# A change to a kernel

A Trainium2 kernel in raw Bass. Each change is traced through the code before it is run; then its result is given, and at the end why.

## The inputs

From the reference program:

~~~python
D_MODEL = 1024
BATCH = 1
SEQ = 256
DEPTH = 2
HEAD_DIM = 64
ATT_WIDTH = D_MODEL // 2
ATT_HEADS = ATT_WIDTH // HEAD_DIM
SG_WIDTH = D_MODEL // 4
SG_GROUPS = 4
SG_GROUP_DIM = SG_WIDTH // SG_GROUPS
CONV_WIDTH = D_MODEL // 4
MIX_WIDTH = ATT_WIDTH + SG_WIDTH + CONV_WIDTH
Q_OFF = 0
K_OFF = Q_OFF + ATT_WIDTH
V_OFF = K_OFF + ATT_WIDTH
SGU_OFF = V_OFF + ATT_WIDTH
SGV_OFF = SGU_OFF + SG_WIDTH
CA_OFF = SGV_OFF + SG_WIDTH
CG_OFF = CA_OFF + CONV_WIDTH
IN_COLS = CG_OFF + CONV_WIDTH
MOBA_BLOCK = 256
MOBA_TOPK = 3
Q_CHUNK = 128
SG_CHUNK = 128
CONV_TAPS = 31
ROPE_THETA = 10000.0
N_EXPERTS = 16
N_EXPERT_GROUPS = 4
EXPERTS_PER_GROUP = N_EXPERTS // N_EXPERT_GROUPS
TOP_K = 2
D_EXPERT = D_MODEL // 2
LN_EPS = 1e-5
NEG = -1e30
DEEPNORM_ALPHA = (2.0 * DEPTH) ** 0.25
DEEPNORM_BETA = (8.0 * DEPTH) ** -0.25
kernel_name = "hymba_moba_gmlp_conformer_grouped_moe"
_drawn_inputs = setup_inputs
def setup_inputs(seed: int = 0) -> dict:
    key = jax.random.key(seed)
    ks = jax.random.split(key, 24)
    f32 = jnp.float32
    nrm = lambda k, shape, sc: jax.random.normal(k, shape, f32) * sc
    gain = lambda k, shape: 1.0 + 0.02 * jax.random.normal(k, shape, f32)
    return {
        "x": jax.random.normal(ks[0], (BATCH, SEQ, D_MODEL), f32),
        "ln_in_g": gain(ks[1], (D_MODEL,)),
        "ln_in_b": nrm(ks[2], (D_MODEL,), 0.02),
        "w_in": nrm(ks[3], (DEPTH, D_MODEL, IN_COLS), D_MODEL ** -0.5),
        "w_out": nrm(ks[4], (DEPTH, MIX_WIDTH, D_MODEL), MIX_WIDTH ** -0.5 * DEEPNORM_BETA),
        "sg_ln_g": gain(ks[5], (DEPTH, SG_WIDTH)),
        "sg_ln_b": nrm(ks[6], (DEPTH, SG_WIDTH), 0.02),
        "sg_w": nrm(ks[7], (DEPTH, SG_GROUPS, SG_CHUNK, SG_CHUNK), SG_CHUNK ** -0.5),
        "sg_b": gain(ks[8], (DEPTH, SG_GROUPS, SG_CHUNK)),
        "conv_w": nrm(ks[9], (DEPTH, CONV_TAPS, CONV_WIDTH), CONV_TAPS ** -0.5),
        "conv_b": nrm(ks[10], (DEPTH, CONV_WIDTH), 0.02),
        "conv_ln_g": gain(ks[11], (DEPTH, CONV_WIDTH)),
        "conv_ln_b": nrm(ks[12], (DEPTH, CONV_WIDTH), 0.02),
        "ln_mix_g": gain(ks[13], (DEPTH, D_MODEL)),
        "ln_mix_b": nrm(ks[14], (DEPTH, D_MODEL), 0.02),
        "w_router": nrm(ks[15], (D_MODEL, N_EXPERTS), D_MODEL ** -0.5),
        "router_bias": nrm(ks[16], (N_EXPERTS,), 0.01),
        "w_gate": nrm(ks[17], (DEPTH, N_EXPERTS, D_MODEL, D_EXPERT), D_MODEL ** -0.5),
        "w_up": nrm(ks[18], (DEPTH, N_EXPERTS, D_MODEL, D_EXPERT), D_MODEL ** -0.5),
        "w_down": nrm(ks[19], (DEPTH, N_EXPERTS, D_EXPERT, D_MODEL), D_EXPERT ** -0.5 * DEEPNORM_BETA),
        "ln_ffn_g": gain(ks[20], (DEPTH, D_MODEL)),
        "ln_ffn_b": nrm(ks[21], (DEPTH, D_MODEL), 0.02),
    }
def setup_inputs(seed=0):
    import zlib
    import numpy as np
    out = dict(_drawn_inputs(seed))
    spreads = {}
    factors = {'sg_ln_g': 14.596,
     'sg_ln_b': 17.202,
     'sg_b': 4.627,
     'conv_b': 3.012,
     'conv_ln_g': 4.413,
     'conv_ln_b': 8.0}
    for name, (base, spread) in spreads.items():
        noise = np.random.default_rng([zlib.crc32(name.encode()), seed]).standard_normal(out[name].shape)
        drawn = base * np.exp(spread * noise) if base else spread * noise
        out[name] = __import__('jax').numpy.asarray(drawn.astype(out[name].dtype))
    for name, factor in factors.items():
        out[name] = (out[name] * factor).astype(out[name].dtype)
    return out
~~~

## The kernel

This version passes the check below. Parts that the changes do not touch are left out, as marked.

~~~python
import math
from contextlib import ExitStack
import numpy as np
import concourse.bass as bass
from concourse import mybir
ALU = mybir.AluOpType
ACT = mybir.ActivationFunctionType
AX_X = mybir.AxisListType.X
F32 = mybir.dt.float32
BF16 = mybir.dt.bfloat16
I32 = mybir.dt.int32
F32R = mybir.dt.float32r
P = 128
SEQ = 256
TB = SEQ // P
D = 1024
KC = D // P
DEPTH = 2
HD = 64
HEADS = 8
ATT = HEADS * HD
SG = 256
# ... lines 23 to 27 left out
EXPERTS = 16
EGROUPS = 4
PER_GROUP = EXPERTS // EGROUPS
DE = 512
FC = DE // P
PAIRS = EXPERTS // 2
SLOTS = 64
# ... lines 35 to 39 left out
BANK = 512
UNIT = 4096
RING = 8
SLABS = 5 + 2
# ... lines 44 to 53 stand in the diff
T_COLS = T_MASK + 256
OUT_CHUNKS = [4, 5, 6, 7, 0, 1, 2, 3]
SPLITS = 4
LN_TILES = 4 * TB
COL_NORMS = 2 * DEPTH
def constants():
    t = np.zeros((P, T_COLS), np.float32)
    half = HD // 2
# ... lines 62 to 73 left out
def trunk(nc, x, ln_in_g, ln_in_b, w_in, w_out, sg_ln_g, sg_ln_b, sg_w, sg_b, conv_w, conv_b,
          conv_ln_g, conv_ln_b, ln_mix_g, ln_mix_b, w_router, router_bias, w_gate, w_up, w_down,
          ln_ffn_g, ln_ffn_b, table, out):
    with ExitStack() as ctx:
        def sb(name, shape, dt=F32):
            return ctx.enter_context(nc.sbuf_tensor(name, [P] + shape, dt))
        def sem(name):
            return ctx.enter_context(nc.semaphore(name))
# ... lines 82 to 97 stand in the diff
        ln_par = sb("ln_par", [2, D])
        col_par = sb("col_par", [COL_NORMS, 2, KC])
        sg_ln = sb("sg_ln", [DEPTH, 2, SG])
# ... lines 101 to 119 left out
        row_sum = sb("row_sum", [TB, HEADS])
        row_inv = sb("row_inv", [TB, HEADS])
        gsum = sb("gsum", [3, TB * EGROUPS])
# ... lines 123 to 130 stand in the diff
        conv_sig = area_a[:, 2048:2560].rearrange("p (c t) -> p c t", c=CB)
        by_cos = [area_b[:, i * 1024:i * 1024 + 512] for i in range(2)]
# ... lines 133 to 146 stand in the diff
        orders = area_b[:, 0:3 * P]
        cmp = area_b[:, 2048:2048 + 2 * TB * EXPERTS * PER_GROUP].rearrange("p (i n) -> p i n", i=2)
        rt_e, score, biased, rank, sel = (
            area_b[:, 2304 + 32 * i:2336 + 32 * i].rearrange("p (b e) -> p b e", b=TB) for i in range(5))
        x_hi = nc.alloc_sbuf_tensor_at("x_hi", [P, KC, SEQ], F32R, offset=xT_at)
        x_lo = nc.alloc_sbuf_tensor_at("x_lo", [P, KC, SEQ], F32R, offset=area_b_at)
# ... lines 153 to 158 stand in the diff
        x_in = [sem(f"x_in{b}") for b in range(TB)]
        table_in = sem("table_in")
# ... lines 161 to 165 left out
        landed = [sem(f"landed{i}") for i in range(RING)]
        first_half_in = sem("first_half_in")
        used = sem("used")
# ... lines 169 to 173 left out
        norm_ready = sem("norm_ready")
        h_ready = sem("h_ready")
# ... lines 176 to 178 left out
        tr_pe = sem("tr_pe")
# ... lines 180 to 213 left out
        router_exp = sem("router_exp")
        mask_ready = sem("mask_ready")
# ... lines 216 to 221 stand in the diff
                self.unit0 = unit0
                self.load0 = unit0 if rounds == 1 and name == "main" else 0
                self.used0 = used0
                self.pair0 = pair0
                self.rounds = rounds
                self.used = used_sem
# ... lines 228 to 234 stand in the diff
            m = Pass("main", used, landed, l * LAYER_UNITS + SLABS, l * LAYER_UNITS + SLABS, l * PAIRS, 1)
            m.s = main_sems
            more_used = sem(f"more{l}_used")
            more_landed = [sem(f"more{l}_landed{i}") for i in range(RING)]
            o = Pass("more", more_used, more_landed, l * LAYER_UNITS + SLABS, RING, 0, ROUNDS - 1)
            o.s = moe_sems(f"more{l}")
# ... lines 241 to 243 left out
        def wait_unit(pe, n):
            pe.wait_ge(landed[n % RING], 16 * (n // RING + 1))
# ... lines 246 to 249 left out
        def _(sp):
            for b in range(TB):
                sp.dma_start(h[:, b, :], x[0, b * P:(b + 1) * P, :]).then_inc(x_in[b], 16)
            sp.dma_start(tab[:, :], table[:, 0:T_BEFORE]).then_inc(table_in, 16)
            for i, (src_in, src_mix, src_ffn) in enumerate(((ln_in_g, ln_mix_g, ln_ffn_g), (ln_in_b, ln_mix_b, ln_ffn_b))):
                sp.dma_start(col_par[:, 0, i, :], src_in.rearrange("(p c) -> p c", c=KC)).then_inc(col_par_in, 16)
                sp.dma_start(col_par[:, 1::2, i, :], src_mix.rearrange("l (p c) -> p l c", c=KC)).then_inc(col_par_in, 16)
                sp.dma_start(col_par[:, 2::2, i, :], src_ffn[0:DEPTH - 1].rearrange("l (p c) -> p l c", c=KC))\
                  .then_inc(col_par_in, 16)
            def load_setup():
                sp.dma_start(ln_par[:, 0, :], bcast_row(ln_in_g, D)).then_inc(par_in, 16)
                sp.dma_start(ln_par[:, 1, :], bcast_row(ln_in_b, D)).then_inc(par_in, 16)
                sp.dma_start(taps_rows[0:DEPTH * TAPS, :], conv_w.rearrange("l k c -> (l k) c")).then_inc(setup_in, 16)
                sp.dma_start(taps_rows[DEPTH * TAPS:, :], conv_b).then_inc(setup_in, 16)
                sp.dma_start(sgb_rows, sg_b.rearrange("l g t -> (l g) t")).then_inc(setup_in, 16)
                sp.dma_start(sgw_rows, sg_w.rearrange("l g t s -> t (l g) s")).then_inc(setup_in, 16)
            def load_small():
                sp.dma_start(orders, table[:, T_BEFORE:T_COLS]).then_inc(small_in, 16)
                sp.dma_start(w_rt[:, :, :], w_router.rearrange("(p c) n -> p c n", c=KC)).then_inc(small_in, 16)
                sp.dma_start(r_bias[:, :], bcast_row(router_bias, EXPERTS)).then_inc(small_in, 16)
# ... lines 270 to 274 left out
            def load_slab(l, i, n):
                if n >= RING:
                    sp.wait_ge(used, n - RING + 1)
# ... lines 278 to 280 left out
                else:
                    src = w_out[l].rearrange("(c p) n -> p c n", p=P)[:, :, (i - 5) * BANK:(i - 4) * BANK]
                if n == 0:
                    sp.dma_start(dst[:, :, CV:], src[:, :, CV:]).then_inc(first_half_in, 16)
# ... lines 285 to 296 stand in the diff
                            w = (w_gate, w_up)[u % 2][l].rearrange("e (p c) n -> p e (c n)", c=KC)
                        else:
                            w = w_down[l].rearrange("e (p c) n -> p e (c n)", c=FC)
                        src = w[:, bass.ds(first, 2), half * 2048:(half + 1) * 2048]
                        at = (ps.unit0 + k) % RING
                        sp.dma_start(ring[:, at, :].rearrange("p (e n) -> p e n", e=2), src)\
                          .then_inc(ps.landed[at], 16)
            for l in range(DEPTH):
                main, more = passes[l]
                for i in range(SLABS):
                    load_slab(l, i, l * LAYER_UNITS + i)
                    if l == 0 and i == 0:
# ... lines 309 to 316 stand in the diff
                    sp.wait_ge(used, (l + 1) * LAYER_UNITS)
# ... lines 318 to 324 stand in the diff
                sp.dma_start(out[0, b * P:(b + 1) * P, :], h[:, b, :]).then_inc(out_done, 16)
            sp.wait_ge(out_done, 16 * TB)
        @block.tensor
        def _(pe):
            def setup():
# ... lines 330 to 335 left out
                pe.transpose(bank[3][:, 256:256 + DEPTH * GROUPS], sgb_rows,
                             ident[0:DEPTH * GROUPS, 0:DEPTH * GROUPS]).then_inc(setup_pe, 1)
# ... lines 338 to 345 left out
            def turn(src, b):
                for half in range(2):
# ... lines 348 to 350 left out
                    mm.then_inc(tr_pe, 1)
# ... lines 352 to 354 left out
            def block_slab(n, b, dst):
# ... lines 356 to 360 left out
                if b == TB - 1:
                    mm.then_inc(used, 1)
                return mm
            def product(l, i, b):
# ... lines 365 to 369 left out
                for k, (x, part) in enumerate(((x_hi, 0), (x_hi, 1), (x_lo, 0))):
                    mm = pe.matmul(bank[4 + 2 * b + n][:, :], x[:, k0, b * P:(b + 1) * P], w[:, part, :],
                                   start=k0 == 0 and k == 0, stop=k0 == KC - 1 and k == 2)
                    if k0 == KC - 1 and b == 0 and k == 0:
                        mm.then_inc(used, 1)
                if b == TB - 1:
                    mm.then_inc(chunk_used, 1)
                return mm
# ... lines 378 to 424 stand in the diff
                    nth("hid", j)
                    for c in range(FC):
                        mm = pe.transpose(bank[2][:, c * P:(c + 1) * P], hid[:, c::FC], ident)
                    mm.then_inc(s["hid_t"], 1)
                def down(j):
                    nth("hidT", j)
                    for u in range(2):
                        w = landed_unit(PAIR_UNITS * j + 4 + u).rearrange("p (e c n) -> p e c n", e=2, c=2)
                        for n in range(2):
                            for c in range(2):
                                for e in range(2):
                                    k = 2 * u + c
                                    mm = pe.matmul(bank[5 + n][e * SLOTS:(e + 1) * SLOTS, :],
                                                   hidT[:, k, e * SLOTS:(e + 1) * SLOTS],
                                                   w[:, e, c, n * BANK:(n + 1) * BANK],
                                                   start=k == 0, stop=k == FC - 1)
# ... lines 441 to 480 stand in the diff
            for l in range(DEPTH):
                u0 = l * LAYER_UNITS
                if l:
                    keep_clock(5, KEEP_NORM)
                for b in range(TB):
                    pe.wait_ge(norm_ready, 2 * TB * l + b + 1)
# ... lines 487 to 497 left out
                mm.then_inc(used, 1)
# ... lines 499 to 587 left out
                mm.then_inc(tr_pe, 1)
# ... lines 589 to 596 left out
                for b in range(TB):
                    pe.wait_ge(norm_ready, 2 * TB * l + TB + b + 1)
# ... lines 599 to 615 left out
                pe.matmul(bank[5][:, 32:48], ones_bf[:, :], mask_row[:, 0, :], start=True, stop=False)
                pe.matmul(bank[5][:, 32:48], ones_bf[:, :], mask_row[:, 1, :], start=False, stop=True)\
# ... lines 618 to 632 stand in the diff
                act.wait_ge(h_ready, free_after)
                act.dma_start(ln_par[:, 0, :], bcast_row(gain, D)).then_inc(par_in, 16)
                act.dma_start(ln_par[:, 1, :], bcast_row(shift, D)).then_inc(par_in, 16)
            def scaled_columns(stage, norm, parts):
                for b, half in parts:
                    act.wait_ge(tr_pe, 4 * stage + 2 * b + half + 1)
                    for i in range(4):
                        c = 4 * half + i
                        ins = act.activation(xT[:, c, b * P:(b + 1) * P], bank[2 * b + half][:, i * P:(i + 1) * P],
                                             ACT.Identity, scale=col_par[:, norm, 0, c:c + 1],
                                             bias=col_par[:, norm, 1, c:c + 1])
                    ins.then_inc(tr_act, 1)
            def w_high(l, i):
                n = l * LAYER_UNITS + 5 + i // KC
                if i % KC == 0:
                    act.wait_ge(landed[n % RING], 16 * (n // RING + 1))
# ... lines 649 to 653 left out
            def x_high(l):
                for half in range(2):
                    for b in range(TB):
                        act.wait_ge(tr_pe, 4 * (3 * l + 1) + TB * half + b + 1)
# ... lines 658 to 691 stand in the diff
                scaled_columns(3 * l, 2 * l, [(0, 0), (1, 0)])
                act.wait_ge(used, l * LAYER_UNITS + 1)
# ... lines 694 to 697 left out
                act.activation(mix[:, :, ATT + SG:D], mix[:, :, ATT + SG:D], ACT.Silu).then_inc(conv_out, 1)
                act.wait_ge(used, l * LAYER_UNITS + 4)
                for b in range(TB):
                    act.activation(uv[:, b, :], bank[6 + b][:, :], ACT.Gelu_apprx_tanh).then_inc(gelu_ready, 1)
                for b in range(TB):
                    act.wait_ge(qkT_pe, 4 * l + 2 * b + 1)
                    act.activation(qkT[:, 0, :, b * P:(b + 1) * P],
                                   bank[b][:, :].rearrange("p (c t) -> p c t", c=4), ACT.Copy).then_inc(qkT_act, 1)
                act.wait_ge(v0_pe, l + 1)
                act.activation(v_rows[:, 0, :], bank[4][:, :], ACT.Copy).then_inc(v_ready, 1)
                for qb in range(TB):
                    act.wait_ge(max_ready, TB * l + qb + 1)
                    for hd in range(HEADS):
# ... lines 711 to 715 left out
                        act.activation(dst, src, ACT.Exp, bias=neg_max[:, qb, hd:hd + 1], scale=SCALE,
                                       accum_out=row_sum[:, qb, hd:hd + 1]).then_inc(exp_done, 1)
                act.wait_ge(used, l * LAYER_UNITS + 5)
                act.activation(v_rows[:, 1, :], bank[5][:, :], ACT.Copy).then_inc(v_ready, 1)
                for g in (1, 3, 5):
                    act.wait_ge(probT_pe, 6 * l + g + 1)
                    act.activation(probT[:, g, :], bank[(g + 6) % 8][:, :], ACT.Copy).then_inc(probT_act, 1)
                act.wait_ge(probT_pe, 6 * (l + 1))
                for i in range(SPLITS - 1):
                    w_high(l, i)
                x_high(l)
# ... lines 727 to 746 stand in the diff
            def inverse_deviations(n):
                for _ in range(n):
# ... lines 749 to 762 left out
            def gain_and_shift(b, first):
                pool.wait_ge(norm_ready, first + b + 1)
                pool.wait_ge(par_in, 32 * (first // TB + 1))
                pool.tensor_tensor(h[:, b, :], normal[:, b, :], ln_par[:, 0, :], ALU.mult).then_inc(gain_step, 1)
                products[0] += 1
                pool.wait_ge(gain_step, products[0])
                pool.tensor_tensor(h[:, b, :], h[:, b, :], ln_par[:, 1, :], ALU.add).then_inc(h_ready, 1)
            def rotate(l, i):
                for b in range(TB):
# ... lines 772 to 776 left out
                    pool.tensor_tensor(o[:, :, 1, :], a[:, :, 1, :], s[:, :, 0, :], ALU.add).then_inc(rot_done, 1)
            for l in range(DEPTH):
                for b in range(TB):
                    gain_and_shift(b, 2 * TB * l)
                rotate(l, 0)
                rotate(l, 1)
# ... lines 783 to 792 stand in the diff
        @block.vector
        def _(dve):
# ... lines 795 to 800 left out
            def norm_stats(src, b, width):
                parts = max(1, width // BANK)
# ... lines 803 to 807 left out
            def norm_variance(b, parts):
# ... lines 809 to 811 left out
                dve.tensor_scalar(var_eps[:, i:i + 1], mv[:, b, 1:2], EPS, None, ALU.add).then_inc(ln_var, 1)
                return i
            def norm_apply(i, src, dst, b, gain, shift, signal):
# ... lines 815 to 817 left out
                dve.scalar_tensor_tensor(out=dst, in0=dst, scalar=rstd[:, i:i + 1], in1=shift,
                                         op0=ALU.mult, op1=ALU.add).then_inc(signal, 1)
            def norm_center(i, src, b):
                dve.wait_ge(ln_rstd, i + 1)
                dve.tensor_scalar(normal[:, b, :], src, mv[:, b, 0:1], rstd[:, i:i + 1], ALU.subtract, ALU.mult)\
                   .then_inc(norm_ready, 1)
# ... lines 824 to 827 left out
            def scaled_columns(stage, norm, blocks=range(TB)):
                for b in blocks:
                    dve.wait_ge(tr_pe, 4 * stage + 2 * b + 2)
                    for c in range(4):
                        ins = dve.tensor_scalar(xT[:, 4 + c, b * P:(b + 1) * P], bank[2 * b + 1][:, c * P:(c + 1) * P],
                                                col_par[:, norm, 0, 4 + c:5 + c], col_par[:, norm, 1, 4 + c:5 + c],
                                                ALU.mult, ALU.add)
                    ins.then_inc(tr_dve, 1)
# ... lines 836 to 855 left out
            def residual(l, b, n):
                half = h[:, b, n * BANK:(n + 1) * BANK]
# ... lines 858 to 869 left out
            def routing(l):
# ... lines 871 to 896 left out
                dve.scalar_tensor_tensor(out=chosen, in0=gsum[:, 1, :].unsqueeze(2).to_broadcast([P, TB * EGROUPS, PER_GROUP]),
                                         scalar=1.0, in1=se.rearrange("p (g j) -> p g j", j=PER_GROUP),
                                         op0=ALU.is_lt, op1=ALU.mult).then_inc(mask_ready, 1)
                dve.wait_ge(mask_ready, l + 1)
                step(dve.tensor_tensor(ra, mask_row[:, :, :].rearrange("p b e -> p (b e)"), sc, ALU.mult))
# ... lines 902 to 959 stand in the diff
                x_norm.append(norm_stats(h[:, b, :], b, D))
            for b in range(TB):
                norm_center(x_norm[b], h[:, b, :], b)
            dve.wait_ge(col_par_in, 16 * 6)
            for l in range(DEPTH):
# ... lines 965 to 976 left out
                dve.tensor_tensor(glu[:, :, PAD:PAD + SEQ], bank[4][:, :].rearrange("p (c t) -> p c t", c=CB),
                                  conv_sig, ALU.mult).then_inc(glu_ready, 1)
                dve.wait_ge(glu_ready, l + 1)
                dve.wait_ge(h_ready, 2 * TB * l + TB)
# ... lines 981 to 993 left out
                if l == 0:
                    dve.wait_ge(small_in, 16 * 7)
                    dve.tensor_copy(before_bf[:, :], orders[:, 0:P]).then_inc(casts, 1)
                    dve.tensor_copy(ident_bf[:, :], ident).then_inc(casts, 1)
# ... lines 998 to 1013 left out
                for qb in range(TB):
# ... lines 1015 to 1024 left out
                    dve.tensor_scalar(neg_max[:, qb, :], row_max[:, qb, :], -SCALE, None, ALU.mult).then_inc(max_ready, 1)
# ... lines 1026 to 1048 left out
                for b in range(TB):
                    if b == 0:
                        dve.wait_ge(proj_pe, l + 1)
                    else:
# ... lines 1053 to 1071 stand in the diff
                        norm_center(norm[b], acc[:, b, :], b)
                else:
                    dve.wait_ge(par_in, 32 * (2 * l + 3))
                    layer_norms(lambda b: acc[:, b, :], lambda b: h[:, b, :], ln_par[:, 0, :], ln_par[:, 1, :], D,
                                result_ready)
_ORDER = ["x", "ln_in_g", "ln_in_b", "w_in", "w_out", "sg_ln_g", "sg_ln_b", "sg_w", "sg_b", "conv_w", "conv_b",
          "conv_ln_g", "conv_ln_b", "ln_mix_g", "ln_mix_b", "w_router", "router_bias", "w_gate", "w_up", "w_down",
          "ln_ffn_g", "ln_ffn_b"]
# ... lines 1080 to 1086 stand in the diff
        arrays[f"in_{name}"] = a
        args.append(nc.dram_tensor(f"in_{name}", a.shape, mybir.dt.from_np(a.dtype), kind="ExternalInput").ap())
# ... lines 1089 to 1094 left out
~~~

## The check

Each version is built for the chip and then run in the instruction-level simulator with its race detector on. The run must end, and the outputs must be finite and agree with the reference within bounds. A version can fail by a data race, a semaphore race, a deadlock, NaN or inf, wrong values, a read of memory that it has not written, or a refusal by the build. The simulator fills memory that was never written with NaN and refuses most reads of bytes that still belong to an earlier tile.

## Change 1, to the kernel above

~~~diff
--- before.py
+++ after.py
@@ -44,10 +44,10 @@
 PAIR_UNITS = 6
 LAYER_UNITS = SLABS + PAIR_UNITS * PAIRS
 SLAB_COLS = [2048, 0, 512, 1536, 1024]
-BODY = 4
-TURNS = BODY * PAIR_UNITS // RING
-ITERS = PAIRS // BODY
-assert BODY * PAIR_UNITS % RING == 0
+GROUP = 4
+TURNS = GROUP * PAIR_UNITS // RING
+ITERS = PAIRS // GROUP
+assert GROUP * PAIR_UNITS % RING == 0
 KEEP_START, KEEP_NORM, KEEP_MIX, KEEP_ROUTER, KEEP_SLOTS = 18, 17, 9, 12, 6
 TR_ACT, TR_DVE = TB + 3, TB + 1
 T_COS, T_SIN, T_IOTA, T_TIE, T_ID, T_BEFORE, T_MASK = 0, 64, 128, 192, 208, 336, 464
@@ -82,16 +82,20 @@
         bank = [ctx.enter_context(nc.psum_tensor(f"bank{i}", [P, BANK], F32)) for i in range(8)]
         ring = sb("ring", [RING, UNIT])
         h = sb("h", [TB, D])
-        xT = sb("xT", [KC, SEQ])
+        acc = h
+        mix = sb("mix", [TB, D])
+        mix_at = nc.sbuf_base - 4 * TB * D
+        normal = mix
+        xT_area = sb("xT_area", [KC * SEQ])
+        xT = xT_area[:, :].rearrange("p (c t) -> p c t", c=KC)
         xT_at = nc.sbuf_base - 4 * KC * SEQ
-        mix = sb("mix", [TB, D])
-        normal = mix
-        acc = mix
         area_a = sb("area_a", [3072])
         area_a_at = nc.sbuf_base - 4 * 3072
         area_b = sb("area_b", [3072])
         area_b_at = nc.sbuf_base - 4 * 3072
         uv = sb("uv", [TB, 2 * SG])
+        uv_at = nc.sbuf_base - 4 * TB * 2 * SG
+        piece_area = sb("piece_area", [2 * TB * D - TB * 2 * SG])
         v_rows = mix[:, :, 0:ATT]
         glu = sb("glu", [CB, PAD + SEQ])
         conv = mix[:, 0, 0:CB * SEQ].rearrange("p (c t) -> p c t", c=CB)
@@ -123,8 +127,9 @@
         mask_row = sb("mask_row", [TB, EXPERTS], BF16)
         wsum = sb("wsum", [2, TB])
         fullest = sb("fullest", [DEPTH], I32)
-        slot = sb("slot", [PAIRS, TB, 2])
-        gate = sb("gate", [PAIRS, TB, 2])
+        slot = sb("slot", [TB, EXPERTS])
+        gate = sb("gate", [TB, EXPERTS])
+        slot_gate = sb("slot_gate", [2])
         qk_rows = area_a[:, 0:2048].rearrange("p (b n) -> p b n", b=TB)
         prob0 = area_a[:, 0:1024].rearrange("p (h k) -> p h k", h=HEADS)
         prob1 = area_a[:, 1024:3072].rearrange("p (h k) -> p h k", h=HEADS)
@@ -133,14 +138,11 @@
         by_sin = [area_b[:, i * 1024 + 512:i * 1024 + 1024] for i in range(2)]
         qkT = area_b[:, 0:2048].rearrange("p (i c t) -> p i c t", i=2, c=HEADS // 2)
         probT = area_b[:, :].rearrange("p (g n) -> p g n", g=6)
-        xe = area_a[:, 0:1024].rearrange("p (c s) -> p c s", c=KC)
-        silu = area_a[:, 1024:1536]
-        hid = area_a[:, 1536:2048]
-        hidT = area_a[:, 2048:2560].rearrange("p (c s) -> p c s", c=FC)
-        y = area_b[:, 0:1024]
-        back = [area_b[:, 1024 + 256 * i:1280 + 256 * i].rearrange("p (b t) -> p b t", b=TB) for i in range(2)]
-        pick = area_b[:, 1536:1792].rearrange("p (b s) -> p b s", b=TB)
-        pick_w = area_b[:, 1792:2048].rearrange("p (b s) -> p b s", b=TB)
+        pick_w = area_b[:, 0:256].rearrange("p (b s) -> p b s", b=TB)
+        silu = area_b[:, 512:1024]
+        hid = area_b[:, 1024:1536]
+        hidT = area_b[:, 1536:2048].rearrange("p (c s) -> p c s", c=FC)
+        unread = area_b[:, 2464:2720]
         sgw_rows = area_a[:, 0:1024].rearrange("p (n s) -> p n s", n=DEPTH * GROUPS)
         taps_rows = area_a[0:DEPTH * TAPS + DEPTH, 1024:1280]
         sgb_rows = area_a[0:DEPTH * GROUPS, 1280:1408]
@@ -153,6 +155,13 @@
         w_split = [nc.alloc_sbuf_tensor_at(f"w_split{i}", [P, 2, BANK], F32R,
                                            offset=area_a_at + i * 4096 if i < 3 else area_b_at + 8192)
                    for i in range(SPLITS)]
+        xe = nc.alloc_sbuf_tensor_at("xe", [P, KC, GROUP * P], F32, offset=xT_at)
+        pick = nc.alloc_sbuf_tensor_at("pick", [P, TB, GROUP * P], F32R, offset=area_a_at + 8192)
+        back = nc.alloc_sbuf_tensor_at("back", [P, TB, P], F32R, offset=area_b_at + 1024)
+        n_hi = nc.alloc_sbuf_tensor_at("n_hi", [P, TB, D], F32R, offset=uv_at)
+        n_lo = nc.alloc_sbuf_tensor_at("n_lo", [P, TB, D], F32R, offset=uv_at + 4 * TB * D)
+        y_hi = nc.alloc_sbuf_tensor_at("y_hi", [P, D], F32R, offset=mix_at)
+        y_lo = nc.alloc_sbuf_tensor_at("y_lo", [P, D], F32R, offset=mix_at + 4 * D)
         ident = tab[:, T_ID:T_ID + P]
         iota = tab[:, T_IOTA:T_IOTA + SLOTS]
         tie = tab[:, T_TIE:T_TIE + 16].rearrange("p (i j) -> p i j", i=4)
@@ -216,6 +225,8 @@
         before_pe = sem("before_pe")
         routed = sem("routed")
         acc_init = sem("acc_init")
+        n_hi_ready = sem("n_hi_ready")
+        n_lo_ready = sem("n_lo_ready")
         dve_step = sem("dve_step")
         class Pass:
             def __init__(self, name, used_sem, landed_sems, unit0, used0, pair0, rounds):
@@ -228,7 +239,8 @@
                 self.landed = landed_sems
         def moe_sems(name):
             return {k: sem(f"{name}_{k}") for k in (
-                "pick", "gathered", "pick_t", "xe", "back", "silu", "hid", "hid_t", "hidT", "down_half", "y", "comb", "added", "renumber")}
+                "pick", "pick_w", "gathered", "xe", "pick_t", "back", "slot_gate", "silu", "hid", "hid_t", "hidT",
+                "down_half", "y_hi", "y_lo", "comb", "added", "renumber")}
         main_sems = moe_sems("moe")
         passes = []
         for l in range(DEPTH):
@@ -285,12 +297,12 @@
                     sp.dma_start(dst[:, :, 0:CV], src[:, :, 0:CV]).then_inc(landed[0], 16)
                 else:
                     sp.dma_start(dst, src).then_inc(landed[n % RING], 16)
-            def load_pairs(l, ps, rnd, it):
-                for j in range(BODY):
-                    first = it * (2 * BODY) + 2 * j
+            def load_pairs(l, ps, pairs, rnd, it):
+                for j in range(pairs):
+                    first = it * (2 * GROUP) + 2 * j
                     for u in range(PAIR_UNITS):
                         k = PAIR_UNITS * j + u
-                        turn = rnd * (ITERS * BODY * PAIR_UNITS) + it * (BODY * PAIR_UNITS)
+                        turn = rnd * (ITERS * GROUP * PAIR_UNITS) + it * (GROUP * PAIR_UNITS)
                         sp.wait_ge(ps.used, turn + (ps.used0 + k - RING + 1))
                         half = u // 2 if u < 4 else u - 4
                         if u < 4:
@@ -309,8 +321,7 @@
                         load_setup()
                     if l == 0 and i == 1:
                         load_small()
-                with sp.Fori(0, ITERS) as it:
-                    load_pairs(l, main, 0, it)
+                load_pairs(l, main, PAIRS, 0, 0)
                 sp.wait_ge(routed, l + 1)
                 n = sp.value_load(fullest[0:1, l:l + 1], min_val=0, max_val=SEQ)
                 with sp.If(n > SLOTS):
@@ -318,7 +329,7 @@
                     sp.sem_inc(more.used, RING)
                     with sp.Fori(0, ROUNDS - 1) as rnd:
                         with sp.Fori(0, ITERS) as it:
-                            load_pairs(l, more, rnd, it)
+                            load_pairs(l, more, GROUP, rnd, it)
                     sp.wait_ge(more.used, RING + (ROUNDS - 1) * PAIRS * PAIR_UNITS)
             for b in range(TB):
                 sp.wait_ge(result_ready, b + 1)
@@ -378,47 +389,51 @@
             def rows_slab(n, banks):
                 for b in range(TB):
                     block_slab(n, b, bank[banks[b]])
-            def experts(l, ps, rnd, it):
+            def experts(l, ps, pairs, rnd, it):
                 s = ps.s
-                pairs_before = rnd * PAIRS + it * BODY
+                pairs_before = rnd * PAIRS + it * GROUP
+                groups_before = rnd * ITERS + it
                 def nth(name, j, k=1, per=1):
                     pe.wait_ge(s[name], pairs_before * per + ((ps.pair0 + j) * per + k))
+                def nth_group(name, g, k, per):
+                    pe.wait_ge(s[name], groups_before * per + ((ps.pair0 // GROUP + g) * per + k))
                 def landed_unit(k):
                     at = (ps.unit0 + k) % RING
                     turns = rnd * (ITERS * TURNS * 16) + it * (TURNS * 16)
                     pe.wait_ge(ps.landed[at], turns + 16 * ((ps.load0 + k) // RING + 1))
                     return ring[:, at, :]
-                def gather(j, halves=(0, 1)):
-                    if 0 in halves:
-                        nth("pick", j, 1, 2)
-                    for c in range(4 * halves[0], 4 * halves[-1] + 4):
+                def gather(g, chunks):
+                    for c in chunks:
+                        if c == 0:
+                            nth_group("pick", g, 2, 2)
+                        if c >= 2:
+                            nth_group("xe", g, c - 1, KC)
+                        elif c == 0 and g:
+                            nth("back", GROUP * g - 1)
+                            nth("slot_gate", GROUP * g - 1)
                         for b in range(TB):
-                            mm = pe.matmul(bank[c // 4][:, (c % 4) * P:(c % 4 + 1) * P], h[:, b, c::KC],
-                                           pick[:, b, :], start=b == 0, stop=b == TB - 1)
-                        if c % 4 == 3:
-                            mm.then_inc(s["gathered"], 1)
-                    if 1 not in halves:
-                        return
-                    nth("pick", j, 2, 2)
-                    if j >= 2:
-                        nth("added", j - 2, 3, 4)
-                    elif j == 1:
-                        nth("back", 0)
+                            for part in (n_hi, n_lo):
+                                mm = pe.matmul(bank[c % 2][:, :], part[:, b, c::KC], pick[:, b, :],
+                                               start=b == 0 and part is n_hi, stop=b == TB - 1 and part is n_lo)
+                        mm.then_inc(s["gathered"], 1)
+                def turn_pick(j):
+                    nth("pick_w", j)
                     for b in range(TB):
-                        mm = pe.transpose(bank[7][:, b * P:(b + 1) * P], pick_w[:, b, :], ident)
+                        mm = pe.transpose(bank[j % 2][:, b * P:(b + 1) * P], pick_w[:, b, :], ident)
                     mm.then_inc(s["pick_t"], 1)
                 def gate_up(j):
+                    g, at = j // GROUP, (j % GROUP) * P
                     for u in range(4):
-                        if u % 2 == 0:
-                            if j == 0 and u == 2:
-                                gather(0, (1,))
-                            nth("xe", j, u // 2 + 1, 2)
+                        if j % GROUP == 0 and u == 2:
+                            gather(g, range(4, KC))
                         w = landed_unit(PAIR_UNITS * j + u).rearrange("p (e c n) -> p e c n", e=2, c=4)
                         for c in range(4):
+                            k = 4 * (u // 2) + c
+                            if j % GROUP == 0 and u % 2 == 0:
+                                nth_group("xe", g, k + 1, KC)
                             for e in range(2):
-                                k = 4 * (u // 2) + c
                                 mm = pe.matmul(bank[2 + u % 2][e * SLOTS:(e + 1) * SLOTS, :],
-                                               xe[:, k, e * SLOTS:(e + 1) * SLOTS], w[:, e, c, :],
+                                               xe[:, k, at + e * SLOTS:at + (e + 1) * SLOTS], w[:, e, c, :],
                                                start=k == 0, stop=k == KC - 1)
                         mm.then_inc(ps.used, 1)
                 def turn_hid(j):
@@ -441,40 +456,37 @@
                             if u == 1 and n == 0:
                                 mm.then_inc(s["down_half"], 1)
                         mm.then_inc(ps.used, 1)
-                def combine(j, parts=range(4)):
-                    nth("back", min(j + 1, BODY - 1))
+                def combine(j, parts):
                     for k in parts:
                         n, b = k // 2, k % 2
+                        if k == 0:
+                            nth("back", j)
                         if b == 0:
-                            nth("y", j, n + 1, 2)
-                        if k == 0 and j == BODY - 1:
-                            nth("added", j - 1, 3, 4)
-                        if k == 1 and j:
-                            nth("added", j - 1, 4, 4)
+                            nth("y_lo", j, n + 1, 2)
                         if k >= 2:
                             nth("added", j, k - 1, 4)
-                        mm = pe.matmul(bank[(7, 4)[k % 2]][:, :], back[j % 2][:, b, :],
-                                       y[:, n * BANK:(n + 1) * BANK], start=True, stop=True)
+                        elif j:
+                            nth("added", j - 1, k + 3, 4)
+                        for part in (y_hi, y_lo):
+                            mm = pe.matmul(bank[(7, 4)[k % 2]][:, :], back[:, b, :], part[:, n * BANK:(n + 1) * BANK],
+                                           start=part is y_hi, stop=part is y_lo)
                         mm.then_inc(s["comb"], 1)
-                gather(0, (0,))
-                for j in range(BODY):
+                gather(0, range(0, 4))
+                for j in range(pairs):
                     gate_up(j)
                     if j == 0:
-                        gather(1, (0,))
-                    elif j < BODY - 1:
-                        combine(j - 1)
+                        turn_pick(0)
+                        turn_hid(0)
                     else:
                         combine(j - 1, (0, 1))
-                    turn_hid(j)
-                    if j == 0:
-                        gather(1, (1,))
-                    elif j < BODY - 1:
-                        gather(j + 1)
-                    else:
+                        turn_hid(j)
                         combine(j - 1, (2, 3))
+                        turn_pick(j)
                     down(j)
-                combine(BODY - 1)
-                nth("added", BODY - 1, 4, 4)
+                    if (j + 1) % GROUP == 0 and j + 1 < pairs:
+                        gather((j + 1) // GROUP, range(0, 4))
+                combine(pairs - 1, range(4))
+                nth("added", pairs - 1, 4, 4)
             pe.wait_ge(pool_const, 3)
             keep_clock(5, KEEP_START)
             pe.wait_ge(table_in, 16)
@@ -618,15 +630,15 @@
                   .then_inc(before_pe, 1)
                 keep_clock(7, KEEP_SLOTS)
                 main, more = passes[l]
-                pe.wait_ge(h_ready, 2 * TB * (l + 1))
-                with pe.Fori(0, ITERS) as it:
-                    experts(l, main, 0, it)
+                pe.wait_ge(n_hi_ready, TB * (l + 1))
+                pe.wait_ge(n_lo_ready, TB * (l + 1))
+                experts(l, main, PAIRS, 0, 0)
                 pe.wait_ge(routed, l + 1)
                 n = pe.value_load(fullest[0:1, l:l + 1], min_val=0, max_val=SEQ)
                 with pe.If(n > SLOTS):
                     with pe.Fori(0, ROUNDS - 1) as rnd:
                         with pe.Fori(0, ITERS) as it:
-                            experts(l, more, rnd, it)
+                            experts(l, more, GROUP, rnd, it)
         @block.scalar
         def _(act):
             def next_params(gain, shift, free_after):
@@ -658,34 +670,38 @@
                         act.activation(x_hi[:, 4 * half:4 * half + 4, b * P:(b + 1) * P],
                                        bank[(5 + 2 * b, b)[half]][:, :].rearrange("p (c t) -> p c t", c=4), ACT.Copy)\
                            .then_inc(x_hi_ready, 1)
-            def experts(l, ps, rnd, it):
+            def normal_high(l, b):
+                act.wait_ge(norm_ready, 2 * TB * l + TB + b + 1)
+                act.activation(n_hi[:, b, :], normal[:, b, :], ACT.Copy).then_inc(n_hi_ready, 1)
+            def experts(l, ps, pairs, rnd, it):
                 s = ps.s
-                pairs_before = rnd * PAIRS + it * BODY
+                pairs_before = rnd * PAIRS + it * GROUP
+                groups_before = rnd * ITERS + it
                 units_before = pairs_before * PAIR_UNITS
                 def nth(name, j, k=1, per=1):
                     act.wait_ge(s[name], pairs_before * per + ((ps.pair0 + j) * per + k))
-                def tokens(j):
-                    for half in range(2):
-                        nth("gathered", j, half + 1, 2)
-                        act.activation(xe[:, 4 * half:4 * half + 4, :],
-                                       bank[half][:, :].rearrange("p (c s) -> p c s", c=4), ACT.Copy)\
+                def tokens(g):
+                    for c in range(KC):
+                        act.wait_ge(s["gathered"], groups_before * KC + ((ps.pair0 // GROUP + g) * KC + c + 1))
+                        act.activation(xe[:, c, :], bank[c % 2][:, :], ACT.Identity,
+                                       scale=col_par[:, 2 * l + 1, 0, c:c + 1], bias=col_par[:, 2 * l + 1, 1, c:c + 1])\
                            .then_inc(s["xe"], 1)
+                for j in range(pairs):
+                    if j % GROUP == 0:
+                        tokens(j // GROUP)
+                    act.wait_ge(ps.used, units_before + (ps.used0 + PAIR_UNITS * j + 3))
+                    act.activation(silu, bank[2][:, :], ACT.Silu).then_inc(s["silu"], 1)
                     nth("pick_t", j)
-                    act.activation(back[j % 2], bank[7][:, 0:SEQ].rearrange("p (b t) -> p b t", b=TB), ACT.Copy)\
-                       .then_inc(s["back"], 1)
-                tokens(0)
-                for j in range(BODY):
-                    act.wait_ge(ps.used, units_before + (ps.used0 + PAIR_UNITS * j + 4))
-                    act.activation(silu, bank[2][:, :], ACT.Silu).then_inc(s["silu"], 1)
-                    if j < BODY - 1:
-                        tokens(j + 1)
+                    act.activation(unread, bank[j % 2][:, 0:SEQ], ACT.Copy, accum_out=slot_gate[:, j % 2:j % 2 + 1])\
+                       .then_inc(s["slot_gate"], 1)
+                    nth("slot_gate", j)
                     for n in range(2):
                         if n == 0:
                             nth("down_half", j)
                         else:
                             act.wait_ge(ps.used, units_before + (ps.used0 + PAIR_UNITS * (j + 1)))
-                        act.activation(y[:, n * BANK:(n + 1) * BANK], bank[5 + n][:, :], ACT.Copy)\
-                           .then_inc(s["y"], 1)
+                        act.activation(y_hi[:, n * BANK:(n + 1) * BANK], bank[5 + n][:, :], ACT.Copy,
+                                       scale=slot_gate[:, j % 2:j % 2 + 1]).then_inc(s["y_hi"], 1)
             act.preload_act_table(ACT.Identity)
             act.wait_ge(col_par_in, 16 * 6)
             for l in range(DEPTH):
@@ -727,20 +743,22 @@
                 act.wait_ge(tr_pe, 4 * (3 * l + 2))
                 for i in range(SPLITS - 1, 2 * KC):
                     w_high(l, i)
-                scaled_columns(3 * l + 2, 2 * l + 1, [(0, 0), (0, 1), (1, 0)])
+                scaled_columns(3 * l + 2, 2 * l + 1, [(0, 0), (0, 1)])
+                normal_high(l, 0)
+                scaled_columns(3 * l + 2, 2 * l + 1, [(1, 0)])
+                normal_high(l, 1)
                 act.wait_ge(router_pe, l + 1)
                 act.activation(rt_e[:, :, :], bank[4][:, 0:TB * EXPERTS].rearrange("p (b e) -> p b e", b=TB),
                                ACT.Exp, scale=-1.0).then_inc(router_exp, 1)
                 next_params(ln_ffn_g[l], ln_ffn_b[l], 2 * TB * l + 2 * TB)
                 main, more = passes[l]
-                with act.Fori(0, ITERS) as it:
-                    experts(l, main, 0, it)
+                experts(l, main, PAIRS, 0, 0)
                 act.wait_ge(routed, l + 1)
                 n = act.value_load(fullest[0:1, l:l + 1], min_val=0, max_val=SEQ)
                 with act.If(n > SLOTS):
                     with act.Fori(0, ROUNDS - 1) as rnd:
                         with act.Fori(0, ITERS) as it:
-                            experts(l, more, rnd, it)
+                            experts(l, more, GROUP, rnd, it)
         @block.gpsimd
         def _(pool):
             norms = [0]
@@ -783,10 +801,10 @@
                 inverse_deviations(TB)
                 inverse_deviations(TB)
                 inverse_deviations(TB)
+                pool.wait_ge(norm_ready, 2 * TB * (l + 1))
                 for b in range(TB):
                     gain_and_shift(b, 2 * TB * l + TB)
                 for b in range(TB):
-                    pool.wait_ge(tr_pe, 4 * (3 * l + 2) + 2 * b + 2)
                     pool.wait_ge(h_ready, 2 * TB * l + TB + b + 1)
                     pool.tensor_scalar(acc[:, b, :], h[:, b, :], ALPHA, 1.0, ALU.mult, ALU.mult).then_inc(acc_init, 1)
                 inverse_deviations(TB)
@@ -902,58 +920,73 @@
                 step(dve.tensor_reduce(wsum[:, 0, :], rank[:, :, :], AX_X, ALU.add))
                 step(dve.reciprocal(wsum[:, 1, :], wsum[:, 0, :]))
                 for b in range(TB):
-                    dve.tensor_scalar(gate[:, :, b, :], rank[:, b, :].rearrange("p (i e) -> p i e", e=2),
-                                      wsum[:, 1, b:b + 1], None, ALU.mult)
+                    dve.tensor_scalar(gate[:, b, :], rank[:, b, :], wsum[:, 1, b:b + 1], None, ALU.mult)
                 dve.wait_ge(before_pe, l + 1)
                 for b in range(TB):
-                    dve.scalar_tensor_tensor(out=slot[:, :, b, :],
-                                             in0=bank[5][:, b * 16:(b + 1) * 16].rearrange("p (i e) -> p i e", e=2), scalar=1.0,
-                                             in1=mask_row[:, b, :].rearrange("p (i e) -> p i e", e=2),
-                                             op0=ALU.add, op1=ALU.mult)
+                    dve.scalar_tensor_tensor(out=slot[:, b, :], in0=bank[5][:, b * 16:(b + 1) * 16], scalar=1.0,
+                                             in1=mask_row[:, b, :], op0=ALU.add, op1=ALU.mult)
                 dve.tensor_reduce(fullest[:, l:l + 1], bank[5][:, 32:48], AX_X, ALU.max).then_inc(routed, 1)
                 dve.wait_ge(routed, l + 1)
-            def experts(l, ps, rnd, it):
+            def normal_low(l, b):
+                dve.wait_ge(n_hi_ready, TB * l + b + 1)
+                dve.tensor_tensor(n_lo[:, b, :], normal[:, b, :], n_hi[:, b, :].bitcast(F32), ALU.subtract)\
+                   .then_inc(n_lo_ready, 1)
+            def experts(l, ps, pairs, rnd, it):
                 s = ps.s
-                pairs_before = rnd * PAIRS + it * BODY
+                pairs_before = rnd * PAIRS + it * GROUP
+                groups_before = rnd * ITERS + it
                 units_before = pairs_before * PAIR_UNITS
                 def nth(name, j, k=1, per=1):
                     dve.wait_ge(s[name], pairs_before * per + ((ps.pair0 + j) * per + k))
-                def picks(j):
-                    if j:
-                        nth("pick_t", j - 1)
-                    elif ps.rounds > 1:
+                def picks(g):
+                    if ps.rounds > 1:
                         dve.wait_ge(s["renumber"], rnd + 1)
-                    pair = it * BODY + j
-                    nums = slot[:, bass.ds(pair, 1), :, :].rearrange("p i b e -> p (i b e)")
-                    wts = gate[:, bass.ds(pair, 1), :, :].rearrange("p i b e -> p (i b e)")
-                    p3 = pick.rearrange("p b (e s) -> p (b e) s", e=2)
-                    w3 = pick_w.rearrange("p b (e s) -> p (b e) s", e=2)
-                    dve.tensor_tensor(p3, iota.unsqueeze(1).to_broadcast([P, 4, SLOTS]),
-                                      nums.unsqueeze(2).to_broadcast([P, 4, SLOTS]), ALU.is_equal)\
-                       .then_inc(s["pick"], 1)
-                    nth("pick", j, 1, 2)
-                    dve.tensor_tensor(w3, p3, wts.unsqueeze(2).to_broadcast([P, 4, SLOTS]), ALU.mult)\
-                       .then_inc(s["pick"], 1)
-                def add_back(j, parts=range(4)):
+                    for b in range(TB):
+                        nums = slot[:, b, bass.ds(it * (2 * GROUP) + 2 * GROUP * g, 2 * GROUP)]
+                        dve.tensor_tensor(pick[:, b, :].rearrange("p (e s) -> p e s", s=SLOTS),
+                                          iota.unsqueeze(1).to_broadcast([P, 2 * GROUP, SLOTS]),
+                                          nums.unsqueeze(2).to_broadcast([P, 2 * GROUP, SLOTS]), ALU.is_equal)\
+                           .then_inc(s["pick"], 1)
+                def weighted_picks(j):
+                    g, at = j // GROUP, (j % GROUP) * P
+                    dve.wait_ge(s["pick"], groups_before * TB + ((ps.pair0 // GROUP + g) * TB + TB))
+                    wts = gate[:, :, bass.ds(it * (2 * GROUP) + 2 * j, 2)]
+                    dve.tensor_tensor(pick_w.rearrange("p b (e s) -> p b e s", e=2),
+                                      pick[:, :, at:at + P].bitcast(F32).rearrange("p b (e s) -> p b e s", e=2),
+                                      wts.unsqueeze(3).to_broadcast([P, TB, 2, SLOTS]), ALU.mult).then_inc(s["pick_w"], 1)
+                def add_back(j, parts):
                     for k in parts:
                         n, b = k // 2, k % 2
                         nth("comb", j, k + 1, 4)
                         a = acc[:, b, n * BANK:(n + 1) * BANK]
                         dve.tensor_tensor(a, a, bank[(7, 4)[k % 2]][:, :], ALU.add).then_inc(s["added"], 1)
                 picks(0)
-                for j in range(BODY):
-                    if j < BODY - 1:
-                        picks(j + 1)
+                weighted_picks(0)
+                for j in range(pairs):
                     nth("silu", j)
+                    dve.wait_ge(ps.used, units_before + (ps.used0 + PAIR_UNITS * j + 4))
                     dve.tensor_tensor(hid, silu, bank[3][:, :], ALU.mult).then_inc(s["hid"], 1)
                     if j:
-                        add_back(j - 1, (0, 1) if j == BODY - 1 else range(4))
+                        add_back(j - 1, (0, 1))
                     nth("hid_t", j)
                     dve.tensor_copy(hidT, bank[2][:, :].rearrange("p (c s) -> p c s", c=FC)).then_inc(s["hidT"], 1)
-                    if j == BODY - 1:
+                    if j:
                         add_back(j - 1, (2, 3))
-                add_back(BODY - 1)
-                nth("added", BODY - 1, 4, 4)
+                    nth("pick_t", j)
+                    dve.tensor_scalar(back[:, :, :], bank[j % 2][:, 0:SEQ].rearrange("p (b t) -> p b t", b=TB), 0.0, None,
+                                      ALU.is_gt).then_inc(s["back"], 1)
+                    if j + 1 < pairs:
+                        if (j + 1) % GROUP == 0:
+                            picks((j + 1) // GROUP)
+                        weighted_picks(j + 1)
+                    for n in range(2):
+                        nth("y_hi", j, n + 1, 2)
+                        half = slice(n * BANK, (n + 1) * BANK)
+                        dve.scalar_tensor_tensor(out=y_lo[:, half], in0=bank[5 + n][:, :],
+                                                 scalar=slot_gate[:, j % 2:j % 2 + 1], in1=y_hi[:, half].bitcast(F32),
+                                                 op0=ALU.mult, op1=ALU.subtract).then_inc(s["y_lo"], 1)
+                add_back(pairs - 1, range(4))
+                nth("added", pairs - 1, 4, 4)
             x_norm = []
             for b in range(TB):
                 dve.wait_ge(x_in[b], 16)
@@ -1053,19 +1086,20 @@
                         dve.wait_ge(chunk_used, 2 * KC * (l + 1))
                     step(residual(l, b, 1))
                     norm_center(norm_variance(b, 2), h[:, b, :], b)
+                normal_low(l, 0)
                 scaled_columns(3 * l + 2, 2 * l + 1, [1])
+                normal_low(l, 1)
                 routing(l)
                 dve.wait_ge(acc_init, TB * (l + 1))
                 main, more = passes[l]
-                with dve.Fori(0, ITERS) as it:
-                    experts(l, main, 0, it)
+                experts(l, main, PAIRS, 0, 0)
                 n = dve.value_load(fullest[0:1, l:l + 1], min_val=0, max_val=SEQ)
                 with dve.If(n > SLOTS):
                     with dve.Fori(0, ROUNDS - 1) as rnd:
-                        dve.tensor_scalar(slot[:, :, :, :], slot[:, :, :, :], -float(SLOTS), None, ALU.add)\
+                        dve.tensor_scalar(slot[:, :, :], slot[:, :, :], -float(SLOTS), None, ALU.add)\
                            .then_inc(more.s["renumber"], 1)
                         with dve.Fori(0, ITERS) as it:
-                            experts(l, more, rnd, it)
+                            experts(l, more, GROUP, rnd, it)
                 if l < DEPTH - 1:
                     norm = [norm_stats(acc[:, b, :], b, D) for b in range(TB)]
                     for b in range(TB):
@@ -1080,7 +1114,7 @@
 def kernel(**inputs):
     import concourse.bacc as bacc
     from concourse.bass_utils import run_bass_kernel_spmd
-    nc = bacc.Bacc("TRN2", target_bir_lowering=False, num_devices=1)
+    nc = bacc.Bacc("TRN2", target_bir_lowering=False, num_devices=1, dynamic_dma_scratch_size=1024)
     arrays, args = {}, []
     for name in _ORDER:
         a = np.ascontiguousarray(inputs[name])
~~~

### Trace

1. The hunks.
   - `BODY` becomes `GROUP` (4). `acc = h` replaces `acc = mix`. `xT` becomes a view of `xT_area`, and `piece_area` (3072 floats) follows `uv`.
   - `slot` and `gate` become [TB, EXPERTS], and `slot_gate` is new.
   - The views of area_b move. `xe`, `pick`, `back`, `n_hi`, `n_lo`, `y_hi` and `y_lo` are placed by address.
   - Semaphores `n_hi_ready` and `n_lo_ready` are new, and the pass semaphores change.
   - The SP, PE, ACT and DVE main passes unroll 8 pairs; the "more" passes keep their loops.
   - PE gathers four pairs at once into banks 0/1, transposes `pick_w` into `bank[j % 2]`, and combines hi and lo parts.
   - ACT applies gain and shift in `tokens`, sums `slot_gate` and writes `y_hi`. DVE writes `back` and `y_lo`.
   - Pool drops its `tr_pe` wait and adds a `norm_ready` wait. The DMA scratch becomes 1024.

2. Placement in bytes. `xe` is 8*512*4 = 16384 from `xT_at`: 8192 of xT_area plus area_a bytes 0..8191. `pick` is 2*512*4 = 4096 at area_a+8192 and ends at 12288, the size of area_a. `n_hi` and `n_lo` take 8192 each from `uv_at`; uv 4096 + piece_area 12288 = 16384, exact. In area_b floats: pick_w 0..255, back 256..511, silu 512..1023, hid to 1535, hidT to 2047, cmp and the score views 2048..2463, unread 2464..2719. Nothing live overlaps.

3. Space. Growth is 12288 bytes plus 8. The visible large items are ring 131072, h+mix+xT 24576, areas 24576, uv+piece 16384, ln_par 8192 and sg_ln 4096, which make 208896. Small tensors are partly left out, so the total cannot be formed. The Trainium skill gives 224 KiB active with 16 KiB scratch, and the scratch argument is cut to 1024; all printed DMAs come from SP and ACT, so the software descriptor path is not used by them. No failure is shown.

4. Does `acc = h` destroy something still read? `norm_center` reads h and writes `normal`. Pool now does `pool.wait_ge(norm_ready, 2 * TB * (l + 1))` before writing h, so both blocks have been read. The removed `tr_pe` wait protected PE's transposes of normal when acc was mix; acc is h now, so that reason is gone. The in-place ALPHA multiply waits `h_ready`, and DVE waits `acc_init` before its first add. PE now gathers from n_hi/n_lo, so h may change. The last `layer_norms` has src = dst = h; its first operation is left out, while the printed second one is elementwise in place.

5. Are `y_hi`/`y_lo` written over `normal` too early? ACT's first y_hi waits `down_half`, behind hidT from DVE, behind `acc_init`, behind pool's reads of normal. `normal_high` is earlier on ACT, `normal_low` earlier on DVE. PE's transposes of normal precede the gathers. For l = 1, `norm_center` writes mix only after `nth("added", pairs - 1, 4, 4)`, so the combine reads are finished.

6. n_hi/n_lo: ACT rounds normal to n_hi after `norm_ready`, and DVE subtracts after `n_hi_ready`. PE waits both at TB*(l+1) = 2, then 4. Gather output is [128 features, 512 slots], one bank. `c::KC` selects feature 8p+c, matching the `(p c)` layout of col_par; norm 2l+1 is the mix norm. Empty slots become the shift vector rather than zero. Their `slot_gate` is 0, so y_hi = y_lo = 0. Values agree.

7. Counts, main pass, l = 1: pair0 = 8, so group base 2. Group 1 needs `gathered` 3*8+c+1, matching 8 per group. `pick` needs 3*2+2 = 8, matching two per group. Units: j = 7, u = 5 gives k = 47 and load wait used0+40. `landed` uses load0+47 with turns 0, as before in total. In "more", `groups_before = rnd * 2 + it` and per-group factors are consistent.

8. Run j = 0. PE gathers c = 0,1, then waits xe 1 and 2 for c = 2,3. `gate_up(0)` takes c = 4..7 at u = 2, by which time ACT can supply each xe. `turn_pick(0)` waits `pick_w`, written before the DVE loop. `turn_hid(0)` waits hid. DVE then does hidT, back, `weighted_picks(1)`, and y_lo after y_hi.

9. Run j = 3 to 4. DVE does back(3), picks(1), weighted_picks(4), y_lo(3). PE after `down(3)` waits pick for group 1, back 3 and slot_gate 3, then writes banks 0/1. For c = 2 it needs ACT's tokens(1), which follows y_hi(3), and that needs only `down(3)`. No cycle. xe is rewritten after `gathered`, behind gate_up(3) on PE; the Trainium skill states that matmuls complete in program order.

10. Last trip, j = 7: combine(6) parts 2,3 wait added(7 of pairs) 1 and 2 of pair 6, supplied after hid. combine(7) waits back 7, y_lo, and added 3 and 4 of pair 6. add_back(7) supplies the rest. It ends.

11. Single buffers. back(j) follows `add_back(j - 1, (2, 3))`, which waits all four combs. y_hi(j) waits down_half(j), behind combine(j-1). pick_w(j+1) follows pick_t(j). silu(j) waits gate_up(j), after hid(j-1). slot_gate(j+2) follows pick_t(j+2), behind combine(j), which waited y_lo(j). Banks 5/6 are rewritten by down(j) after y_lo(j-1) 1 and 2. Bank 2 after `used`+3 is complete for silu, since u = 3 writes bank 3; DVE waits +4 for bank 3.

12. Bank `j % 2` has two readers after pick_t(j): ACT's `unread` sum and DVE's `ALU.is_gt`. Nothing orders them. They only read, so data cannot change in a memory model. The Trainium skill's PSUM page, however, says that ScalarE and VectorE reads of one bank and quadrant at once raise PSUM_COLLISION on the chip. DVE usually comes from add_back(j-1, 3), so overlap depends on timing. Whether the check counts two reads is not shown. This stays open as a risk.

13. Operand legality. `weighted_picks` has up to three free dims (b, e, s), which fits a 3-D pattern if the partition is counted separately. PSUM has at most one DVE input in each new operation. Every F32R operand is written through an F32R name. `ACT.Copy` with a pointer scale is new in the printed lines; the Trainium skill allows a pointer scale on ACTIVATE. The gate is a positive weight over a sum, so `is_gt 0` recovers the 0/1 pick.

14. Weighing: data, counts and waits all close. The riskiest new access is the shared read of `bank[j % 2]`; its later overwrite is closed by `nth("back", GROUP * g - 1)` with `nth("slot_gate", GROUP * g - 1)`, and by the combine waits. The read-read overlap is only possible and harmless to values in a memory model, and the remaining risk is a builder rule. The forecast is a pass, with a bank conflict as the leading alternative.

Verdict before the run: it passes the check (chance of passing: 76 in 100).

### Result

The version failed with a data race.

~~~text
PsumBankConflict: PSUM bank conflict (core 0): DVE READ(bank0) and the earlier Activation READ(bank0) both use PSUM bank 0, partitions 0-31, and nothing orders them: the earlier instruction is Activation instruction #84 and engine DVE is only synchronized with Activation instructions through #83.
Prior Instruction I-4203 : ACT Activation wait:S[moe_pick_t]>=1 out=[dt.float32@area_b_set+2464:[[3072, 128], [1, 256]], dt.float32@slot_gate_set:[[2, 128], [1, 1]]] in=[dt.float32@bank0_set:[[512, 128], [1, 256]], 0, 1, 0] func=ActivationFunctionType.Copy  update:S[moe_slot_gate]++1
Current Instruction I-5294 : DVE TensorScalarPtr wait:S[moe_pick_t]>=1 out=[dt.float32r@back_57_set:[[256, 128], [1, 256]]] in=[dt.float32@bank0_set:[[512, 128], [1, 256]], 0] op0=AluOpType.is_gt reverse0=False op1=AluOpType.bypass reverse1=False apply_transpose=False is_tensor_scalar_addr=False is_scalar_tensor_tensor=False is_tensor_tensor_scan=False negate_second_output=False  update:S[moe_back]++1
~~~

## Trying a fix

Step 12 left this open. ACT instruction #84, the `unread` sum, and the DVE `ALU.is_gt` copy into `back` both read bank 0 after `moe_pick_t>=1`, with DVE synchronized only through #83. DVE needs a wait on `slot_gate` of pair j before its read.

~~~diff
--- before.py
+++ after.py
@@ -974,4 +974,5 @@
                         add_back(j - 1, (2, 3))
                     nth("pick_t", j)
+                    nth("slot_gate", j)
                     dve.tensor_scalar(back[:, :, :], bank[j % 2][:, 0:SEQ].rearrange("p (b t) -> p b t", b=TB), 0.0, None,
                                       ALU.is_gt).then_inc(s["back"], 1)
~~~

ACT increments `slot_gate` once per pair at the end of its bank read, so the count `pair0 + j + 1` orders the two reads in both passes. ACT's sum needs only silu and `pick_t`, neither behind `back(j)`, so no cycle arises. Banks 5 and 6 already have DVE behind `y_hi`. No space is added. What remains is a fault that the first one hid, in the later pairs, the second layer or the values. Chance of passing: 82 in 100.

The patched version passed the check.

The run confirms that one wait orders the two reads and that the check finds nothing else; whether the run entered the "more" pass is not shown, and the patched version was not run on a chip. It cures the fault. Only the overlap of the two reads is given up; the kept `pick_t` wait is now implied. The forecast's count, "`pair0 + j + 1`" in "both passes", fits the main pass only: in "more", `nth` also adds `pairs_before`. No other printed place needs the mend.

## Why change 1 failed

The rule that decides is that of the Trainium skill's PSUM page: two engines may not access one bank and quadrant at once, reads against reads included. The check enforces it too. Before the change ACT alone read the transposed picks, out of bank 7, and wrote `back` itself, so no second reader needed an order.

On a chip, where the reads overlap, the page measures an error status and mostly wrong data for colliding readers.

The trace in hindsight. Step 12 found the exact pair and said "Nothing orders them". It then set the fault aside on the ground that reads cannot change data, and left open whether the check counts two reads. It cited the PSUM page's collision rule but passed over what the same page says of colliding readers: mostly wrong data.

Its remark that DVE "usually comes from add_back(j-1, 3)" gives no order with ACT, and at j = 0 `if j:` skips that call altogether. Comparing `nth("pick_t", j)` in both engines, and looking for a `slot_gate` wait on DVE before the read, shows again that nothing orders the two reads.

Step 14 repeated the error: "harmless to values in a memory model" became a pass, and the waits it named close only PE's later overwrite of the bank, not the two reads. So its "data, counts and waits all close" is false for the waits, and "the remaining risk is a builder rule" is false too: the open risk was a rule of the chip, which the check enforces. The counts in steps 7 and 10 hold.

To carry over. When a change lets two engines access the same PSUM bank and quadrant, look for a wait, or a chain of waits, that starts one access after the other has completed, even if both only read. A semaphore that both wait for does not order them against each other.
